# A change to a kernel

A Trainium2 kernel in Tile. Each change is traced through the code before it is run; then its result is given, and at the end why.

## The reference

~~~python
import numpy as np
def setup_inputs():
    B, S, N, D = (16, 4096, 2048, 512)
    return {'x': np.random.randn(B, S, D).astype(np.float32), 'indices': np.sort(np.stack([np.random.choice(S, N, replace=False) for _ in range(B)]), axis=1).astype(np.int64), 'w': np.random.randn(D, D).astype(np.float32)}
def reference(x, indices, w):
    B, S, D = x.shape
    N = indices.shape[1]
    b_idx = np.arange(B)[:, None]
    gathered = x[b_idx, indices, :].copy()
    cs = np.cumsum(gathered, axis=1)
    return np.matmul(cs, w).astype(np.float32)
import numpy as _np_drawn
_drawn = setup_inputs
def setup_inputs():
    _np_drawn.random.seed(137565180)
    return _drawn()
~~~

## The kernel

This version passes the check below.

~~~python
from contextlib import ExitStack
import concourse.bass as bass
import concourse.tile as tile
from concourse import bass_utils, mybir
from concourse.masks import make_identity
from concourse._compat import with_exitstack
P = 128
FP32 = mybir.dt.float32
FP16 = mybir.dt.float16
U32 = mybir.dt.uint32
@with_exitstack
def kernel_body(
    ctx: ExitStack,
    tc: tile.TileContext,
    x: bass.AP,
    indices: bass.AP,
    w: bass.AP,
    out: bass.AP,
):
    nc = tc.nc
    B, S, D = x.shape
    N = indices.shape[1]
    R = 2
    Q = P // R
    DC = D // P
    NT = N // P
    T = B * NT
    FIRST = 2
    AHEAD = 44
    assert D == 512 and N % (R * P) == 0 and T % P == 0
    x_flat = x.rearrange("b s d -> (b s) d")
    const = ctx.enter_context(tc.tile_pool(name="const", bufs=1))
    gp = ctx.enter_context(tc.tile_pool(name="gp", bufs=AHEAD + 4))
    csp = ctx.enter_context(tc.tile_pool(name="csp", bufs=5))
    outp = ctx.enter_context(tc.tile_pool(name="outp", bufs=10))
    psA = ctx.enter_context(tc.tile_pool(name="psA", bufs=3, space=bass.MemoryType.PSUM))
    psB = ctx.enter_context(tc.tile_pool(name="psB", bufs=5, space=bass.MemoryType.PSUM))
    ctx.enter_context(tc.manual_schedule())
    idx_first = const.tile([P, FIRST, 2], U32)
    with nc.allow_non_contiguous_dma(reason="a few indices, one per partition"):
        nc.sync.dma_start(
            out=idx_first[:],
            in_=indices[0, 0 : FIRST * P].bitcast(U32).rearrange("(t p w) -> p t w", p=P, w=2),
        )
    KI = T // P
    idx_rows = indices.bitcast(U32).rearrange("b (t q) -> (b t) q", q=2 * P)
    idx64 = const.tile([P, KI, 2 * P], U32)
    for k in range(KI):
        nc.sync.dma_start(out=idx64[:, k, :], in_=idx_rows[k * P : (k + 1) * P, :])
    w32 = const.tile([P, DC, D], FP32)
    nc.sync.dma_start(out=w32[:], in_=w.rearrange("(c p) d -> p c d", p=P))
    ut = const.tile([P, R, Q], FP16)
    nc.gpsimd.memset(ut[:], 1.0)
    nc.gpsimd.affine_select(
        out=ut[:],
        in_=ut[:],
        compare_op=mybir.AluOpType.is_ge,
        fill=0.0,
        base=0,
        pattern=[[1, R], [R, Q]],
        channel_multiplier=-1,
    )
    ident = const.tile([P, P], FP32)
    make_identity(nc, ident[:])
    idxf = const.tile([P, KI, P], FP32)
    idxg = const.tile([P, KI, P], U32)
    w16 = const.tile([P, DC, D], FP16)
    g16s, cst, obs = {}, {}, {}
    def gather(t):
        g16s[t] = gp.tile([P, D], FP16, name="g16")
        ap = idx_first[:, t, 0:1] if t < FIRST else idxg[:, t // P, t % P : t % P + 1]
        nc.gpsimd.indirect_dma_start(
            out=g16s[t][:],
            out_offset=None,
            in_=x_flat,
            in_offset=bass.IndirectOffsetOnAxis(ap=ap, axis=0),
            element_offset=(t // NT) * S * D,
        )
    def cumsum_tile(t):
        g, r = divmod(t, R)
        if r == 0:
            cst[g] = csp.tile([P, DC, R, P], FP16, name="csT")
        csT = cst[g]
        g16 = g16s.pop(t)
        pa = psA.tile([P, DC, R, Q], FP32, name="pa")
        for c in range(DC):
            nc.tensor.matmul(
                out=pa[:, c],
                lhsT=g16[:, c * P : (c + 1) * P],
                rhs=ut[:],
                start=(c == 0),
                stop=(c == DC - 1),
            )
        dst = csT[:, :, :, r * Q : (r + 1) * Q]
        if t % NT == 0:
            nc.vector.tensor_copy(out=dst, in_=pa[:])
            return
        if r == 0:
            last = cst[g - 1][:, :, R - 1, P - 1 : P]
        else:
            last = csT[:, :, R - 1, r * Q - 1 : r * Q]
        nc.vector.tensor_tensor(
            out=dst,
            in0=pa[:],
            in1=last.unsqueeze(2).broadcast_to([P, DC, R, Q]),
            op=mybir.AluOpType.add,
        )
    def project_tile(t):
        g, r = divmod(t, R)
        if r == 0:
            obs[g] = outp.tile([P, R, D], FP32, name="ob")
        csT = cst[g]
        pb = psB.tile([P, D], FP32, name="pb")
        for c in range(DC):
            nc.tensor.matmul(
                out=pb[:],
                lhsT=csT[:, c, r, :],
                rhs=w16[:, c, :],
                start=(c == 0),
                stop=(c == DC - 1),
            )
        nc.scalar.copy(out=obs[g][:, r, :], in_=pb[:])
        if r == R - 1:
            b, h = divmod(g, NT // R)
            dst = out[b, h * R * P : (h + 1) * R * P, :].rearrange("(p j) d -> p j d", j=R)
            nc.sync.dma_start(out=dst, in_=obs.pop(g)[:])
    for t in range(FIRST):
        gather(t)
    for k in range(KI):
        nc.vector.tensor_copy(out=idxf[:, k, :], in_=idx64[:, k, 0::2])
        idx_ps = psB.tile([P, P], FP32, name="idx_ps", tag="pb")
        nc.tensor.transpose(out=idx_ps[:], in_=idxf[:, k, :], identity=ident[:])
        nc.vector.tensor_copy(out=idxg[:, k, :], in_=idx_ps[:])
    for t in range(FIRST, AHEAD):
        gather(t)
    nc.scalar.copy(out=w16[:], in_=w32[:])
    LAG = R
    for t in range(T + LAG):
        if t + AHEAD < T:
            gather(t + AHEAD)
        if t < T:
            cumsum_tile(t)
        if t >= LAG:
            project_tile(t - LAG)
_INS = ['x', 'indices', 'w']
_OUTS = [((16, 2048, 512), 'float32')]
def kernel(**inputs):
    import numpy as _np
    import concourse.bacc as _bacc
    import concourse.tile as _tile
    from concourse import mybir as _mybir
    from concourse.bass_utils import run_bass_kernel_spmd as _run
    nc = _bacc.Bacc("TRN2", target_bir_lowering=False, num_devices=1)
    arrays, args = {}, []
    for name in _INS:
        a = _np.ascontiguousarray(inputs[name])
        if a.dtype.kind in "iu":
            a = a.astype(_np.int64)
        arrays[f"in_{name}_dram"] = a
        args.append(nc.dram_tensor(f"in_{name}_dram", a.shape, _mybir.dt.from_np(a.dtype), kind="ExternalInput").ap())
    for i, (shape, dtype) in enumerate(_OUTS):
        dt = _mybir.dt.from_np(_np.dtype(dtype))
        args.append(nc.dram_tensor(f"out_{i}_dram", shape, dt, kind="ExternalOutput").ap())
    with _tile.TileContext(nc) as tc:
        kernel_body(tc, *args)
    r = _run(nc, [arrays], core_ids=[0])
    got = tuple(r.results[0][f"out_{i}_dram"] for i in range(len(_OUTS)))
    return got[0]
~~~

## The check

Each version is built for the chip and then run in the instruction-level simulator with its race detector on. The run must end, and the outputs must be finite and agree with the reference within bounds. A version can fail by a data race, a semaphore race, a deadlock, NaN or inf, wrong values, a read of memory that it has not written, or a refusal by the build. The simulator fills memory that was never written with NaN and refuses most reads of bytes that still belong to an earlier tile. Tile gives a tile its slot at its first write; tiles of one tag take their slots in the order in which the code first writes them, while other ready work may be reordered; a deadlock over slots is found when the kernel is built.

## Change 1, to the kernel above

~~~diff
--- before.py
+++ after.py
@@ -2,12 +2,19 @@
 import concourse.bass as bass
 import concourse.tile as tile
 from concourse import bass_utils, mybir
-from concourse.masks import make_identity
 from concourse._compat import with_exitstack
 P = 128
 FP32 = mybir.dt.float32
 FP16 = mybir.dt.float16
 U32 = mybir.dt.uint32
+class Lane:
+    def __init__(self, eng):
+        self.eng = eng
+        self.seen = {}
+    def need(self, sem, value):
+        if value > 0 and self.seen.get(sem.num, 0) < value:
+            self.eng.wait_ge(sem, value)
+            self.seen[sem.num] = value
 @with_exitstack
 def kernel_body(
     ctx: ExitStack,
@@ -25,31 +32,143 @@
     DC = D // P
     NT = N // P
     T = B * NT
-    FIRST = 2
-    AHEAD = 44
+    G = T // R
+    GB = NT // R
+    KI = T // P
+    FIRST = R
+    NG = 16
+    NA = 4
+    NB = 2
+    NC = 4
+    NO = 8
+    AH = 2
     assert D == 512 and N % (R * P) == 0 and T % P == 0
     x_flat = x.rearrange("b s d -> (b s) d")
     const = ctx.enter_context(tc.tile_pool(name="const", bufs=1))
-    gp = ctx.enter_context(tc.tile_pool(name="gp", bufs=AHEAD + 4))
-    csp = ctx.enter_context(tc.tile_pool(name="csp", bufs=5))
-    outp = ctx.enter_context(tc.tile_pool(name="outp", bufs=10))
-    psA = ctx.enter_context(tc.tile_pool(name="psA", bufs=3, space=bass.MemoryType.PSUM))
-    psB = ctx.enter_context(tc.tile_pool(name="psB", bufs=5, space=bass.MemoryType.PSUM))
-    ctx.enter_context(tc.manual_schedule())
+    ps = ctx.enter_context(tc.tile_pool(name="ps", bufs=1, space=bass.MemoryType.PSUM))
     idx_first = const.tile([P, FIRST, 2], U32)
+    idx64 = const.tile([P, KI, 2 * P], U32)
+    idxf = const.tile([P, KI, P], FP32)
+    idxg = const.tile([P, KI, P], U32)
+    w32 = const.tile([P, DC, D], FP32)
+    w16 = const.tile([P, DC, D], FP16)
+    ut = const.tile([P, R, Q], FP16)
+    ident = const.tile([P, P], FP32)
+    g16 = [const.tile([P, R, D], FP16, name=f"g16_{i}") for i in range(NG // R)]
+    cst = [const.tile([P, DC, R, P], FP16, name=f"cst{i}") for i in range(NC)]
+    ob = [const.tile([P, R, D], FP32, name=f"ob{i}") for i in range(NO)]
+    pa = [ps.tile([P, DC, R, Q], FP32, name=f"pa{i}") for i in range(NA)]
+    pb = [ps.tile([P, R, D], FP32, name=f"pb{i}") for i in range(NB)]
+    ctx.enter_context(tc.tile_critical(no_gpsimd_drain=False))
+    def sem(name):
+        return tc.alloc_semaphore(name)
+    s_first, s_w, s_ut, s_wc, s_if, s_pt, s_prep = (
+        sem(f"s_{n}") for n in ("first", "w", "ut", "wc", "if", "pt", "prep")
+    )
+    s_idx = [sem(f"s_idx{k}") for k in range(KI)]
+    s_g = [sem(f"s_g{i}") for i in range(NG)]
+    s_o = [sem(f"s_o{i}") for i in range(NO)]
+    s_a = sem("s_a")
+    s_d = sem("s_d")
+    s_b = sem("s_b")
+    s_e = sem("s_e")
+    pool, pe, dve, act, sp = (
+        Lane(e) for e in (nc.gpsimd, nc.tensor, nc.vector, nc.scalar, nc.sync)
+    )
+    def gather(t):
+        g, r = divmod(t, R)
+        pool.need(s_a, R * (g + 1) - NG)
+        if t < FIRST:
+            pool.need(s_first, 16)
+            ap = idx_first[:, t, 0:1]
+        else:
+            pool.need(s_prep, t // P + 1)
+            ap = idxg[:, t // P, t % P : t % P + 1]
+        nc.gpsimd.indirect_dma_start(
+            out=g16[g % (NG // R)][:, r, :],
+            out_offset=None,
+            in_=x_flat,
+            in_offset=bass.IndirectOffsetOnAxis(ap=ap, axis=0),
+            element_offset=(t // NT) * S * D,
+        ).then_inc(s_g[t % NG], 16)
+    def sums(t):
+        g, r = divmod(t, R)
+        pe.need(s_g[t % NG], 16 * (t // NG + 1))
+        pe.need(s_ut, 2)
+        pe.need(s_d, t - NA + 1)
+        for c in range(DC):
+            mm = nc.tensor.matmul(
+                out=pa[t % NA][:, c],
+                lhsT=g16[g % (NG // R)][:, r, c * P : (c + 1) * P],
+                rhs=ut[:],
+                start=(c == 0),
+                stop=(c == DC - 1),
+            )
+        mm.then_inc(s_a, 1)
+    def carry(t):
+        g, r = divmod(t, R)
+        dve.need(s_b, R * (g - NC + 1))
+        dve.need(s_a, t + 1)
+        dst = cst[g % NC][:, :, :, r * Q : (r + 1) * Q]
+        if t % NT == 0:
+            nc.vector.tensor_copy(out=dst, in_=pa[t % NA][:]).then_inc(s_d, 1)
+            return
+        e = (r - 1) % R
+        last = cst[(t - 1) // R % NC][:, :, R - 1, e * Q + Q - 1 : e * Q + Q]
+        dve.need(s_d, t)
+        nc.vector.tensor_tensor(
+            out=dst,
+            in0=pa[t % NA][:],
+            in1=last.unsqueeze(2).broadcast_to([P, DC, R, Q]),
+            op=mybir.AluOpType.add,
+        ).then_inc(s_d, 1)
+    def project(g, j):
+        pe.need(s_wc, 1)
+        pe.need(s_d, R * (g + 1))
+        pe.need(s_e, g - NB + 1)
+        for c in range(DC):
+            mm = nc.tensor.matmul(
+                out=pb[g % NB][:, j],
+                lhsT=cst[g % NC][:, c, j, :],
+                rhs=w16[:, c, :],
+                start=(c == 0),
+                stop=(c == DC - 1),
+            )
+        mm.then_inc(s_b, 1)
+    def drain(g):
+        act.need(s_o[g % NO], 16 * (g // NO))
+        act.need(s_b, R * (g + 1))
+        nc.scalar.copy(out=ob[g % NO][:], in_=pb[g % NB][:]).then_inc(s_e, 1)
+    def store(g):
+        b, h = divmod(g, GB)
+        dst = out[b, h * R * P : (h + 1) * R * P, :].rearrange("(p j) d -> p j d", j=R)
+        sp.need(s_e, g + 1)
+        nc.sync.dma_start(out=dst, in_=ob[g % NO][:]).then_inc(s_o[g % NO], 16)
     with nc.allow_non_contiguous_dma(reason="a few indices, one per partition"):
         nc.sync.dma_start(
             out=idx_first[:],
             in_=indices[0, 0 : FIRST * P].bitcast(U32).rearrange("(t p w) -> p t w", p=P, w=2),
-        )
-    KI = T // P
+        ).then_inc(s_first, 16)
     idx_rows = indices.bitcast(U32).rearrange("b (t q) -> (b t) q", q=2 * P)
-    idx64 = const.tile([P, KI, 2 * P], U32)
-    for k in range(KI):
-        nc.sync.dma_start(out=idx64[:, k, :], in_=idx_rows[k * P : (k + 1) * P, :])
-    w32 = const.tile([P, DC, D], FP32)
-    nc.sync.dma_start(out=w32[:], in_=w.rearrange("(c p) d -> p c d", p=P))
-    ut = const.tile([P, R, Q], FP16)
+    for k in range(KI):
+        nc.sync.dma_start(
+            out=idx64[:, k, :], in_=idx_rows[k * P : (k + 1) * P, :]
+        ).then_inc(s_idx[k], 16)
+    nc.sync.dma_start(out=w32[:], in_=w.rearrange("(c p) d -> p c d", p=P)).then_inc(s_w, 16)
+    for g in range(G):
+        store(g)
+    for g in range(G - NO, G):
+        sp.need(s_o[g % NO], 16 * (g // NO + 1))
+    nc.gpsimd.memset(ident[:], 1.0)
+    nc.gpsimd.affine_select(
+        out=ident[:],
+        in_=ident[:],
+        compare_op=mybir.AluOpType.is_equal,
+        fill=0.0,
+        base=0,
+        pattern=[[-1, P]],
+        channel_multiplier=1,
+    ).then_inc(s_ut, 1)
     nc.gpsimd.memset(ut[:], 1.0)
     nc.gpsimd.affine_select(
         out=ut[:],
@@ -59,89 +178,36 @@
         base=0,
         pattern=[[1, R], [R, Q]],
         channel_multiplier=-1,
-    )
-    ident = const.tile([P, P], FP32)
-    make_identity(nc, ident[:])
-    idxf = const.tile([P, KI, P], FP32)
-    idxg = const.tile([P, KI, P], U32)
-    w16 = const.tile([P, DC, D], FP16)
-    g16s, cst, obs = {}, {}, {}
-    def gather(t):
-        g16s[t] = gp.tile([P, D], FP16, name="g16")
-        ap = idx_first[:, t, 0:1] if t < FIRST else idxg[:, t // P, t % P : t % P + 1]
-        nc.gpsimd.indirect_dma_start(
-            out=g16s[t][:],
-            out_offset=None,
-            in_=x_flat,
-            in_offset=bass.IndirectOffsetOnAxis(ap=ap, axis=0),
-            element_offset=(t // NT) * S * D,
-        )
-    def cumsum_tile(t):
-        g, r = divmod(t, R)
-        if r == 0:
-            cst[g] = csp.tile([P, DC, R, P], FP16, name="csT")
-        csT = cst[g]
-        g16 = g16s.pop(t)
-        pa = psA.tile([P, DC, R, Q], FP32, name="pa")
-        for c in range(DC):
-            nc.tensor.matmul(
-                out=pa[:, c],
-                lhsT=g16[:, c * P : (c + 1) * P],
-                rhs=ut[:],
-                start=(c == 0),
-                stop=(c == DC - 1),
-            )
-        dst = csT[:, :, :, r * Q : (r + 1) * Q]
-        if t % NT == 0:
-            nc.vector.tensor_copy(out=dst, in_=pa[:])
-            return
-        if r == 0:
-            last = cst[g - 1][:, :, R - 1, P - 1 : P]
-        else:
-            last = csT[:, :, R - 1, r * Q - 1 : r * Q]
-        nc.vector.tensor_tensor(
-            out=dst,
-            in0=pa[:],
-            in1=last.unsqueeze(2).broadcast_to([P, DC, R, Q]),
-            op=mybir.AluOpType.add,
-        )
-    def project_tile(t):
-        g, r = divmod(t, R)
-        if r == 0:
-            obs[g] = outp.tile([P, R, D], FP32, name="ob")
-        csT = cst[g]
-        pb = psB.tile([P, D], FP32, name="pb")
-        for c in range(DC):
-            nc.tensor.matmul(
-                out=pb[:],
-                lhsT=csT[:, c, r, :],
-                rhs=w16[:, c, :],
-                start=(c == 0),
-                stop=(c == DC - 1),
-            )
-        nc.scalar.copy(out=obs[g][:, r, :], in_=pb[:])
-        if r == R - 1:
-            b, h = divmod(g, NT // R)
-            dst = out[b, h * R * P : (h + 1) * R * P, :].rearrange("(p j) d -> p j d", j=R)
-            nc.sync.dma_start(out=dst, in_=obs.pop(g)[:])
-    for t in range(FIRST):
+    ).then_inc(s_ut, 1)
+    for t in range(T):
         gather(t)
     for k in range(KI):
-        nc.vector.tensor_copy(out=idxf[:, k, :], in_=idx64[:, k, 0::2])
-        idx_ps = psB.tile([P, P], FP32, name="idx_ps", tag="pb")
-        nc.tensor.transpose(out=idx_ps[:], in_=idxf[:, k, :], identity=ident[:])
-        nc.vector.tensor_copy(out=idxg[:, k, :], in_=idx_ps[:])
-    for t in range(FIRST, AHEAD):
-        gather(t)
-    nc.scalar.copy(out=w16[:], in_=w32[:])
-    LAG = R
-    for t in range(T + LAG):
-        if t + AHEAD < T:
-            gather(t + AHEAD)
-        if t < T:
-            cumsum_tile(t)
-        if t >= LAG:
-            project_tile(t - LAG)
+        dve.need(s_idx[k], 16)
+        nc.vector.tensor_copy(out=idxf[:, k, :], in_=idx64[:, k, 0::2]).then_inc(s_if, 1)
+    for k in range(KI):
+        pe.need(s_ut, 1)
+        pe.need(s_if, k + 1)
+        nc.tensor.transpose(
+            out=pb[k % NB][:, 0, :P], in_=idxf[:, k, :], identity=ident[:]
+        ).then_inc(s_pt, 1)
+    for k in range(KI):
+        dve.need(s_pt, k + 1)
+        nc.vector.tensor_copy(out=idxg[:, k, :], in_=pb[k % NB][:, 0, :P]).then_inc(s_prep, 1)
+    for t in range(T):
+        carry(t)
+    for t in range(R * AH):
+        sums(t)
+    pe.need(s_prep, KI)
+    for g in range(G):
+        for j in range(R):
+            t = R * (g + AH) + j
+            if t < T:
+                sums(t)
+            project(g, j)
+    act.need(s_w, 16)
+    nc.scalar.copy(out=w16[:], in_=w32[:]).then_inc(s_wc, 1)
+    for g in range(G):
+        drain(g)
 _INS = ['x', 'indices', 'w']
 _OUTS = [((16, 2048, 512), 'float32')]
 def kernel(**inputs):
~~~

### Trace

**Step 1. The diff in order.**
- The header drops `make_identity` and adds `Lane`, which emits `wait_ge` and remembers the highest value per semaphore.
- Constants: G=128, GB=8, KI=2, NG=16, NA=4, NB=2, NC=4, NO=8, AH=2 (T=256, NT=16).
- Pools gp, csp, outp, psA and psB become fixed tiles: 8 g16, 4 cst, 8 ob, 4 pa, 2 pb.
- `tc.manual_schedule()` becomes `tc.tile_critical(...)` with hand semaphores.
- gather, sums, carry, project, drain and store carry their own waits.
- Code is grouped per engine: SP loads and stores, Pool masks and gathers, DVE, PE, ACT.
- The identity is built inline. The copy out of pb covers both halves at once.

**Step 2. Space.** One pa tile is 4·2·64·4 = 2048 B, one bank, so four banks. One pb tile is 2·512·4 = 4096 B, two banks, so four more. The total is 8 of 8 banks. SBUF per partition: g16 16 KiB, cst 8 KiB, ob 32 KiB, w32 8 KiB, w16 4 KiB, and about 5 KiB of index and mask tiles. This is far below 208 KiB. Semaphores: 7+2+16+8+4 = 37.

**Step 3. Gather slots.** Gather t writes `g16[g % 8][:, r]`. Does anything still read it? The previous user is sums(t-16). `pool.need(s_a, R * (g + 1) - NG)` gives 2 at g=8, so sums(0) and sums(1) are complete. At g=64 it gives 114, covering sums(112) and (113), the users of slot 0 in group 56. At g=127 it gives 240, covering t=238 and 239. The increment sits on the last matmul, and the Trainium skill's TensorE page says matmuls complete in program order.

**Step 4. Sharing of s_g.** Each s_g takes 16 per gather, and sums(t) waits for `16 * (t // NG + 1)`. Could gather t+16 fill the count for gather t? It issues only after sums(t), which already waited for gather t in full. At t=255 the wait is 256, exactly 16 gathers.

**Step 5. Indices.** Gathers 0 and 1 wait for s_first 16. Gathers 2..127 wait for s_prep 1, and 128..255 for s_prep 2. DVE copies even words to idxf after s_idx[k]. PE transposes after `s_ut` 1 and `s_if` k+1, and DVE writes idxg after s_pt k+1. Column t%128 of block t//128 holds tile t, as before.

**Step 6. Masks on Pool.** memset of ident, affine_select in place, then memset and affine_select of ut, with no wait between each pair. Is that an unordered read after write? The skill's GPSIMD hazard is a read of partitions that a different Q7 core wrote. Here each partition is read and rewritten in place, so each core meets only its own earlier output, in its own order. Whether the detector accepts this is not stated; a residual risk stays. For `s_ut` 1, each core handles ident before ut, so the first increment belongs to ident; sums waits for 2.

**Step 7. pa banks.** sums(t) waits s_d ≥ t-3. sums(4) needs carry(0), sums(128) needs s_d 125, meaning carry(124), the previous user of pa[0]. carry(t) waits s_a ≥ t+1. PE and DVE therefore never hold one pa bank together. `start` at c=0 clears the bank's bits; c=1..3 write disjoint columns with clear bits and overwrite.

**Step 8. Carry.** For t=1, e=0, the column is 63 of cst[0]. For t=2, e=1, the column is 127 of cst[0]. For t=255, `254 // 2 % 4` = 3, column 63. These match the old columns P-1 and r*Q-1. DVE reading what it just wrote is closed by `dve.need(s_d, t)`, the wait that a same-engine dependency needs. Overwriting cst[g%4] waits s_b ≥ 2(g-3): g=4 gives 2, both projects of group 0; g=127 gives 248, groups up to 123. At t=16 the copy has no s_d 16 wait, but the old reads of cst[0] belong to carries up to t=10, and carry(15) waited for s_d 15, so those have ended.

**Step 9. Project and drain.** project(g, j) waits s_wc, s_d ≥ 2(g+1), and s_e ≥ g-1. For g=2 this is s_e 1, drain(0), the previous user of pb[0]. drain(g) waits s_b ≥ 2g+2, so both banks are finished. Is the one read across two banks legal on ScalarE? The skill's advanced details say trn2 can read several PSUM banks with one instruction, and 1024 elements are within the 4K limit. The shapes [P,2,512] agree.

**Step 10. pb shared with the transposes.** They write pb[0] and pb[1], and DVE reads these. `pe.need(s_prep, KI)` stands before the first project, so both reads are over. While DVE reads pb[0], PE may write pb[1], another bank. sums(0..3) before it touch only pa.

**Step 11. Output slots.** drain(8) waits s_o[0] ≥ 16, store(0) landed. drain(127) waits s_o[7] ≥ 240, fifteen stores. store(g) waits s_e ≥ g+1. A slot never has two stores in flight, since the next needs the drain that waited. SP ends by waiting for 256 on all eight.

**Step 12. Deadlock.** PE order: two transposes, sums(0..3), s_prep 2, then sums(4), project(0,0), sums(5), project(0,1). The transposes need Pool's ident and DVE's idxf, neither of which waits on PE. Gathers 2 and 3 need s_prep 1, which needs only a transpose. sums(4) needs carry(0), which needs sums(0). In the middle, sums(2g+4+j) needs s_d 2g+1+j; carry(2g+j) needs s_b 2g-6, already passed. ACT begins with w16 after s_w, which SP issues before its first store wait. At g=126 and 127 no sums is issued and the projects need s_d 254 and 256, all reachable. No cycle.

**Step 13. Order in the text.** store reads ob, and gather reads idxg, in code printed before their writers. These are separate engine streams, and s_e and s_prep order them at run time. How the builder tracks first writes inside `tile_critical` is not among the printed lines.

**Step 14. Weighing.** Every buffer reuse has a wait with the right count. The riskiest new access is DVE's read of the carry column it has just written, closed by `dve.need(s_d, t)`. What remains is the unwaited memset and affine_select on Pool and the builder's treatment of the critical section. The forecast is that the version should pass.

Verdict before the run: it passes the check (chance of passing: 79 in 100).

### Result

The version failed with a data race.

~~~text
RaceCondition: Single-core race (core 0)
READ(ident_68) without proper synchronization with prior op WRITE(ident_68) which is Pool instruction #5, but this READ is only synchronized with Pool instructions through #4.
Prior Instruction I-365 :  PL Memset out=[dt.float32@ident_68_set:[[128, 128], [1, 128]]] mode=Const constant=1065353216 
Current Instruction I-366 :  PL TensorScalarAffineSelect out=[dt.float32@ident_68_set:[[128, 128], [1, 128]]] in=[R[Pool_zero], dt.float32@ident_68_set:[[128, 128], [1, 128]]] base=0 pattern=[[-1, 128]] channel_multiplier=1 compare_op=AluOpType.is_equal fill_value=nan  update:S[s_ut]++1
~~~

## Trying a fix

The message names Pool instruction #5, `nc.gpsimd.memset(ident[:], 1.0)`, and the `affine_select` that reads `ident` in place and adds 1 to `s_ut`. That read is synchronized only through Pool #4, so program order is not accepted as ordering it after the write. Step 6 saw the pair without a wait and argued it away core by core. The change set this off: under `tc.tile_critical` the inline identity gets no automatic semaphore, and the memset increments none. The `ut` pair has the same gap. A repair can supply an increment on each memset and a Pool wait before each in-place select. `s_ut` cannot take these increments without altering the counts that PE waits for, so a semaphore of its own, `s_ms`, serves both pairs.

~~~diff
--- before.py
+++ after.py
@@ -69,4 +69,5 @@
     s_g = [sem(f"s_g{i}") for i in range(NG)]
     s_o = [sem(f"s_o{i}") for i in range(NO)]
+    s_ms = sem("s_ms")
     s_a = sem("s_a")
     s_d = sem("s_d")
@@ -160,5 +161,6 @@
     for g in range(G - NO, G):
         sp.need(s_o[g % NO], 16 * (g // NO + 1))
-    nc.gpsimd.memset(ident[:], 1.0)
+    nc.gpsimd.memset(ident[:], 1.0).then_inc(s_ms, 1)
+    pool.need(s_ms, 1)
     nc.gpsimd.affine_select(
         out=ident[:],
@@ -170,5 +172,6 @@
         channel_multiplier=1,
     ).then_inc(s_ut, 1)
-    nc.gpsimd.memset(ut[:], 1.0)
+    nc.gpsimd.memset(ut[:], 1.0).then_inc(s_ms, 1)
+    pool.need(s_ms, 2)
     nc.gpsimd.affine_select(
         out=ut[:],
~~~

Each select now starts only after its own memset has completed: `s_ms` reaches 1 for `ident` and 2 for `ut`. The second increment is issued after the wait for 1, so the count cannot be filled early. The waits depend only on Pool's preceding instructions and add no cycle; semaphores rise from 37 to 38. The `s_ut` counts stay as they were. The remaining risk is a later race that this early stop hid, since the gathers and carries had hardly run. Chance of passing: 82 in 100.

The patched version passed the check.

The run confirms that no race is left that the detector reports, and that `s_ms` adds no deadlock. The patched version was not run on a chip. The patch cures the reported fault with a real ordering and keeps the whole change. It gives up the overlap of each memset with its own select across the Q7 cores. The `ut` hunk was not tested alone, so its need is not proven.

## Why change 1 failed

The rule that decides the case comes from the message: Pool issue order alone does not cover an in-place read after a write; a wait or an explicit drain must. In the passing kernel the `ut` pair and `make_identity` stood outside `tile_critical`, where Tile generated the waits.

On a chip, all operands start at partition 0 and cover 128 partitions, so each Q7 core reads only what it wrote. The Trainium skill's GPSIMD page names the hazard for partitions that a different core wrote, and says a core starts the next instruction after finishing its own share. By that, only the checker objects.

The trace in hindsight. Step 6 asked the right question and answered it for the chip. For the race detector it said only that its acceptance "is not stated" and left "a residual risk", although the check fails any version on a reported race.

The printed code gave the sign. Inside `tile_critical` every ordering between these instructions is written by hand, and step 8 credits `dve.need(s_d, t)` for the same kind of same-engine read after write. No Pool counterpart exists in the failing version: `pool` waits only on `s_a`, `s_first` and `s_prep`.

Step 14 names the unwaited memset and affine_select again, yet ranks the carry read, which has its wait, as the riskiest new access and forecasts a pass. The patched version leaves the gather, carry, project and drain thresholds and the final 256 as they were, and it passes.

To carry over. When a kernel moves from Tile's generated waits to a `tile_critical` section with hand semaphores, list each instruction that reads as an operand what an earlier instruction on the same engine wrote, Pool setup included, and require a wait or an explicit drain that covers the write before the read. One wait may cover several writes. Same-core Pool partitions settle the chip, not the race detector.
